# A change to a kernel

A Trainium2 kernel in Tile. Each change is traced through the code before it is run; then its result is given, and at the end why.

## The inputs

From the reference program:

~~~python
D_MODEL = 2048
BATCH = 1
SEQ = 256
DEPTH = 1
CHUNK = 64
Q_BLOCK = 128
ATT_HEADS = 4
ATT_HEAD_DIM = 128
ATT_V_DIM = 2 * ATT_HEAD_DIM
ATT_WIDTH = ATT_HEADS * ATT_V_DIM
ROPE_THETA = 10000.0
CONV_CH = D_MODEL - ATT_WIDTH
CONV_WIDTH = 31
QK_COLS = ATT_HEADS * 2 * ATT_HEAD_DIM
IN_COLS = 2 * QK_COLS + ATT_WIDTH + 2 * CONV_CH
MIX_WIDTH = ATT_WIDTH + CONV_CH
FFN_HIDDEN = int(math.ceil(8 * D_MODEL / 3 / 256) * 256)
EPS = 1e-6
LN_EPS = 1e-5
kernel_name = "hybrid_diffattn_conformerconv_block"
_drawn_inputs = setup_inputs
def setup_inputs(seed: int = 0) -> dict:
    key = jax.random.key(seed)
    ks = jax.random.split(key, 20)
    f32 = jnp.float32
    L = DEPTH
    d = ATT_HEAD_DIM
    nrm = lambda k, shape, s: jax.random.normal(k, shape, f32) * s
    return {
        "x": jax.random.normal(ks[0], (BATCH, SEQ, D_MODEL), f32),
        "norm1_g": 1.0 + nrm(ks[1], (L, D_MODEL), 0.02),
        "w_in": nrm(ks[2], (L, D_MODEL, IN_COLS), D_MODEL ** -0.5),
        "q_norm_g": 1.0 + nrm(ks[3], (L, d), 0.02),
        "k_norm_g": 1.0 + nrm(ks[4], (L, d), 0.02),
        "lambda_q1": nrm(ks[5], (L, d), 0.1),
        "lambda_k1": nrm(ks[6], (L, d), 0.1),
        "lambda_q2": nrm(ks[7], (L, d), 0.1),
        "lambda_k2": nrm(ks[8], (L, d), 0.1),
        "subln_g": 1.0 + nrm(ks[9], (L, ATT_V_DIM), 0.02),
        "conv_w": nrm(ks[10], (L, CONV_WIDTH, 1, CONV_CH), CONV_WIDTH ** -0.5),
        "conv_b": nrm(ks[11], (L, CONV_CH), 0.02),
        "conv_ln_g": 1.0 + nrm(ks[12], (L, CONV_CH), 0.02),
        "conv_ln_b": nrm(ks[13], (L, CONV_CH), 0.02),
        "w_out": nrm(ks[14], (L, MIX_WIDTH, D_MODEL), MIX_WIDTH ** -0.5),
        "norm2_g": 1.0 + nrm(ks[15], (L, D_MODEL), 0.02),
        "w_gate": nrm(ks[16], (L, D_MODEL, FFN_HIDDEN), D_MODEL ** -0.5),
        "w_up": nrm(ks[17], (L, D_MODEL, FFN_HIDDEN), D_MODEL ** -0.5),
        "w_down": nrm(ks[18], (L, FFN_HIDDEN, D_MODEL), FFN_HIDDEN ** -0.5),
    }
def setup_inputs(seed=0):
    import zlib
    import numpy as np
    out = dict(_drawn_inputs(seed))
    spreads = {}
    factors = {'norm1_g': 2.857,
     'q_norm_g': 5.88,
     'k_norm_g': 5.66,
     'lambda_k2': 3.823,
     'subln_g': 5.333,
     'conv_b': 3.369,
     'conv_ln_g': 6.362,
     'conv_ln_b': 7.004,
     'norm2_g': 4.373}
    for name, (base, spread) in spreads.items():
        noise = np.random.default_rng([zlib.crc32(name.encode()), seed]).standard_normal(out[name].shape)
        drawn = base * np.exp(spread * noise) if base else spread * noise
        out[name] = __import__('jax').numpy.asarray(drawn.astype(out[name].dtype))
    for name, factor in factors.items():
        out[name] = (out[name] * factor).astype(out[name].dtype)
    return out
~~~

## The kernel

This version passes the check below.

~~~python
import math
from collections import deque
from contextlib import ExitStack
import numpy as np
import concourse.bass as bass
import concourse.tile as tile
from concourse import mybir
from concourse.masks import make_identity
from concourse._compat import with_exitstack
F32 = mybir.dt.float32
F32R = mybir.dt.float32r
AF = mybir.ActivationFunctionType
ALU = mybir.AluOpType
AX = mybir.AxisListType
P = 128
D = 2048
S = 256
NM = S // P
CHUNK = 64
H = 4
DH = 128
E = 2 * DH
CC = 1024
NCT = CC // P
W = 31
FF = 5632
KD = D // P
N = 512
EPS = 1e-6
LN_EPS = 1e-5
LAMBDA_INIT = 0.8 - 0.6 * math.exp(0.0)
THETA = 10000.0
MASKED = -3.0e38
ROWS = (("norm1_g", "g1", KD), ("norm2_g", "g2", KD), ("subln_g", "sg", 2),
        ("conv_b", "cb", NCT), ("conv_ln_g", "lg", NCT), ("conv_ln_b", "lb", NCT))
VECS = ("q_norm_g", "k_norm_g", "lambda_q1", "lambda_k1", "lambda_q2", "lambda_k2")
NR = sum(n for _, _, n in ROWS)
AT = {key: sum(n for _, _, n in ROWS[:i]) for i, (_, key, _) in enumerate(ROWS)}
NK = 2
WARM = 14
DEBUG = 1
AHEAD = 3
RAW_BUFS = 5
AUX = 4
HL_BUFS = 4
KTILE_US = 1.29
TAP_US = 0.396
LO_US = 0.568
FGROUPS = (6, 5)
def rope_constants():
    inv = np.float32(THETA) ** (-np.arange(0, DH, 2, dtype=np.float32) / np.float32(DH))
    ang = np.arange(S, dtype=np.float32)[:, None] * inv[None, :].astype(np.float32)
    c, s = np.cos(ang), np.sin(ang)
    return np.ascontiguousarray(
        np.stack([np.concatenate([c, c], -1), np.concatenate([-s, s], -1)], 1).astype(np.float32)
    )
@with_exitstack
def tile_block(
    ctx: ExitStack,
    tc: tile.TileContext,
    x, w_in, conv_w, w_out, w_gate, w_up, w_down, gains, vecs, rope, out,
):
    nc = tc.nc
    PSUM = bass.MemoryType.PSUM
    act, dve, pool, pe, sp = nc.scalar, nc.vector, nc.gpsimd, nc.tensor, nc.sync
    const = ctx.enter_context(tc.tile_pool(name="const", bufs=1))
    lhs = ctx.enter_context(tc.tile_pool(name="lhs", bufs=KD))
    wp = ctx.enter_context(tc.tile_pool(name="wp", bufs=4))
    small = ctx.enter_context(tc.tile_pool(name="small", bufs=4))
    prestack = ExitStack()
    pre = prestack.enter_context(tc.tile_pool(name="pre", bufs=2))
    acc_ps = ctx.enter_context(tc.tile_pool(name="acc", bufs=4, space=PSUM))
    aux_ps = ctx.enter_context(tc.tile_pool(name="aux", bufs=AUX, space=PSUM))
    h = [const.tile([P, D], F32, tag=f"h{m}", name=f"h{m}") for m in range(NM)]
    ident = const.tile([P, P], F32, tag="ident", name="ident")
    make_identity(nc, ident)
    neghalf = const.tile([P, 8], F32, tag="neghalf", name="neghalf")
    pool.memset(neghalf, -0.5)
    warm = aux_ps.tile([P, N], F32, tag="aux", name="ps_warm")
    for _ in range(WARM):
        pe.transpose(warm[:, :P], ident, ident)
    rows = const.tile([NR, P], F32, tag="rows", name="rows")
    act.dma_start(out=rows, in_=gains)
    act.copy(small.tile([P, 8], F32, tag="rsq", name="first"), neghalf)
    cols = const.tile([P, NR], F32, tag="cols", name="cols")
    def gain_columns():
        ps = aux_ps.tile([P, N], F32, tag="aux", name="ps_cols")
        pe.transpose(ps[:, :NR], rows, ident[:NR, :NR])
        act.copy(cols, ps[:, :NR])
    def col(key, k):
        return cols[:, AT[key] + k : AT[key] + k + 1]
    cw = const.tile([P, NCT, W], F32, tag="cw", name="cw")
    gcs = {}
    neg_lam = const.tile([P, 1], F32, tag="neg_lam", name="neg_lam")
    cw_rows = [pre.tile([W, N], F32, tag="va", name="cw_rows") for _ in range(CC // N)]
    rt = pre.tile([P, NM, 2, DH], F32, tag="vb", name="rt")
    gb = pre.tile([P, 2, DH], F32, tag="p1", name="gb")
    lamv = pre.tile([P, 4, DH], F32, tag="vc", name="lamv")
    for i in range(CC // N):
        pool.dma_start(out=cw_rows[i], in_=conv_w.rearrange("o w i c -> (o w i) c")[:, i * N : (i + 1) * N])
    for t, v in ((gb, vecs[:2]), (lamv, vecs[2:])):
        pool.dma_start(out=t, in_=v.rearrange("(o v) d -> o v d", o=1).to_broadcast(list(t.shape)))
    pool.dma_start(out=rt, in_=rope.rearrange("(m p) c d -> p m c d", p=P))
    def late_constants():
        pw = aux_ps.tile([P, N], F32, tag="aux", name="ps_cw")
        for ct in range(NCT):
            pe.transpose(pw[:, ct * W : (ct + 1) * W], cw_rows[ct * P // N][:, ct * P % N : ct * P % N + P], ident[:W, :W])
        act.copy(cw.rearrange("p c w -> p (c w)"), pw[:, : NCT * W])
        yield
        pool.tensor_scalar(cols[:, AT["sg"] : AT["sg"] + 2], cols[:, AT["sg"] : AT["sg"] + 2],
                           1.0 - LAMBDA_INIT, 0.0, ALU.mult, ALU.add)
        pool.tensor_scalar(gb[:, 0, :], gb[:, 0, :], 1.0 / math.sqrt(DH), 0.0, ALU.mult, ALU.add)
        hd = DH // 2
        for i, key in enumerate("qk"):
            for m in range(NM):
                t = const.tile([P, 2, DH], F32, tag=f"gcs{key}{m}", name=f"gcs{key}{m}")
                pool.tensor_tensor(t[:, 0, :], rt[:, m, 0, :], gb[:, i, :], ALU.mult)
                pool.tensor_tensor(t[:, 1, :hd], rt[:, m, 1, :hd], gb[:, i, hd:], ALU.mult)
                pool.tensor_tensor(t[:, 1, hd:], rt[:, m, 1, hd:], gb[:, i, :hd], ALU.mult)
                gcs[key, m] = t
        lp = pre.tile([P, 2, DH], F32, tag="att", name="lp")
        for i in range(2):
            pool.tensor_tensor(lp[:, i, :], lamv[:, 2 * i, :], lamv[:, 2 * i + 1, :], ALU.mult)
        for _ in range(4):
            yield
        ls = const.tile([P, 2], F32, tag="ls", name="ls")
        dve.tensor_reduce(ls, lp, AX.X, ALU.add)
        yield
        le = const.tile([P, 2], F32, tag="le", name="le")
        act.activation(le, ls, AF.Exp)
        pool.tensor_tensor(neg_lam, le[:, 1:2], le[:, 0:1], ALU.subtract)
        pool.tensor_scalar(neg_lam, neg_lam, 1.0, -LAMBDA_INIT, ALU.mult, ALU.add)
    def rsqrt_mean(dst, ss, n, eps):
        k = dst.shape[-1]
        t = small.tile([P, 8], F32, tag="rsq", name="rsq")
        pool.tensor_scalar(t[:, :k], ss, 1.0 / n, eps, ALU.mult, ALU.add)
        pool.tensor_tensor(dst, t[:, :k], neghalf[:, :k], ALU.pow)
    def lhs_pair(pfx, k):
        hi = lhs.tile([P, S], F32R, tag="lhi", name=f"{pfx}hi{k}")
        lo = lhs.tile([P, S], F32R, tag="llo", name=f"{pfx}lo{k}")
        return hi, lo
    def split_scaled(pair, src, scale):
        hi, lo = pair
        act.activation(hi, src, AF.Copy, scale=scale)
        dve.scalar_tensor_tensor(lo, src, scale, hi.bitcast(F32), ALU.mult, ALU.subtract)
    running = []
    def start(gen):
        running.append(gen)
    def resume():
        for g in list(running):
            if next(g, StopIteration) is StopIteration:
                running.remove(g)
    def lag(n):
        for _ in range(n):
            yield
    held = [0]
    def room(n, hold=0):
        while held[0] + n > AUX:
            yield
        held[0] += hold
    side = deque()
    credit = [0.0]
    def spend(us):
        credit[0] -= us
    def run_side():
        credit[0] = min(credit[0] + KTILE_US, KTILE_US)
        while side and credit[0] > 0:
            us, fn = side.popleft()
            spend(us)
            fn()
    chunks = []
    before = {}
    def block(w, c0, ks, xs, done=None, bkey=None, first=True, last=True):
        ks = list(ks)
        bkey = bkey if bkey is not None else ("b", len(chunks))
        for i in range(0, len(ks), NK):
            part = ks[i : i + NK]
            end = i + NK >= len(ks)
            chunks.append(dict(w=w, k0=part[0], nk=len(part), c0=c0, xs=xs, bkey=bkey,
                               first=first and i == 0, last=last and end, done=done if end else None))
    def split_chunk(fine, w, k0, nk, c0, **_):
        raw = wp.tile([P, NK, N], F32, tag="raw", name="raw", bufs=RAW_BUFS)
        parts = [(c0, N)] if isinstance(c0, int) else c0
        o = 0
        for c, n in parts:
            sp.dma_start(out=raw[:, :nk, o : o + n],
                         in_=w[k0 * P : (k0 + nk) * P, c : c + n].rearrange("(k p) n -> p k n", p=P))
            o += n
        hi = wp.tile([P, NK, N], F32R, tag="whi", name="whi", bufs=HL_BUFS)
        lo = wp.tile([P, NK, N], F32R, tag="wlo", name="wlo", bufs=HL_BUFS)
        step = 1 if fine else nk
        for j in range(0, nk, step):
            js = slice(j, j + step)
            act.copy(hi[:, js, :], raw[:, js, :])
            dve.tensor_tensor(lo[:, js, :], raw[:, js, :], hi[:, js, :].bitcast(F32), ALU.subtract)
        spend(LO_US * nk)
        return hi, lo
    def operand(xs, k):
        while (pair := xs(k)) is None:
            if DEBUG: print("late", k, len(side))
            while side:
                side.popleft()[1]()
            resume()
        return pair
    accs = {}
    def multiply(c, hi, lo):
        key = c["bkey"]
        if c["first"]:
            accs[key] = [acc_ps.tile([P, N], F32, tag="acc", name="acc") for _ in range(NM)]
        ps = accs[key]
        nk = c["nk"]
        for j in range(nk):
            xhi, xlo = operand(c["xs"], c["k0"] + j)
            for m in range(NM):
                ms = slice(m * P, (m + 1) * P)
                pe.matmul(ps[m], xhi[:, ms], hi[:, j, :], start=c["first"] and j == 0, stop=False)
                pe.matmul(ps[m], xlo[:, ms], hi[:, j, :], start=False, stop=False)
        resume()
        run_side()
        for m in range(NM):
            ms = slice(m * P, (m + 1) * P)
            for j in range(nk):
                xhi, _ = operand(c["xs"], c["k0"] + j)
                pe.matmul(ps[m], xhi[:, ms], lo[:, j, :], start=False, stop=c["last"] and j == nk - 1)
        resume()
        run_side()
        if c["done"]:
            start(c["done"](ps))
    def run_chunks():
        ready = deque()
        n = len(chunks)
        i = 0
        for t in range(n):
            while i < min(n, t + 1 + lead(t)):
                if i in before:
                    before[i]()
                ready.append(split_chunk(i < 2, **chunks[i]))
                i += 1
            multiply(chunks[t], *ready.popleft())
        while running:
            resume()
    xT = {}
    rstd1 = [const.tile([P, 1], F32, tag=f"rstd1_{m}", name=f"rstd1_{m}") for m in range(NM)]
    ss1 = [small.tile([P, KD // NK], F32, tag=f"ss1_{m}", name=f"ss1_{m}", bufs=1) for m in range(NM)]
    def square_sum(src, accum, **kw):
        junk = pre.tile([P, N], F32, tag="junk", name="junk", bufs=1)
        act.activation(junk[:, : src.shape[-1]], src, AF.Square, accum_out=accum, **kw)
    def x_load(c):
        cs = slice(c * NK * P, (c + 1) * NK * P)
        for m in range(NM):
            sp.dma_start(out=h[m][:, cs], in_=x[m * P : (m + 1) * P, cs])
    def x_chunk(c):
        for k in range(c * NK, (c + 1) * NK):
            ps = aux_ps.tile([P, N], F32, tag="aux", name="ps_x")
            for m in range(NM):
                pe.transpose(ps[:, m * P : (m + 1) * P], h[m][:, k * P : (k + 1) * P], ident)
            xT[k] = lhs_pair("x", k)
            split_scaled(xT[k], ps[:, :S], col("g1", k))
    def x_squares():
        for c in range(KD // NK):
            while len(xT) < (c + 1) * NK:
                yield
            for m in range(NM):
                square_sum(h[m][:, c * NK * P : (c + 1) * NK * P], ss1[m][:, c : c + 1])
            yield
        for m in range(NM):
            ss = small.tile([P, 1], F32, tag="ss1", name="ss1")
            dve.tensor_reduce(ss, ss1[m], AX.X, ALU.add)
            rsqrt_mean(rstd1[m], ss, D, EPS)
    NB = N // P
    HN = N // 2
    upad = [pre.tile([P, NB, S + W - 1], F32, tag=f"upad{b}", name=f"upad{b}", bufs=1) for b in range(CC // N)]
    for b in range(CC // N):
        pool.memset(upad[b][:, :, : W - 1], 0.0)
    y = pre.tile([P, NCT, S], F32, tag="y", name="y", bufs=1)
    def glu_done(b, ps):
        yield
        sig = []
        for m in range(NM):
            sig.append(pre.tile([P, HN], F32, tag="p1", name="sig"))
            act.activation(sig[m], ps[m][:, :HN], AF.Sigmoid, scale=rstd1[m])
        yield from lag(2)
        us = []
        for m in range(NM):
            u = pre.tile([P, HN], F32, tag="wt", name="u", bufs=4)
            dve.scalar_tensor_tensor(u, ps[m][:, HN:], rstd1[m], sig[m], ALU.mult, ALU.mult)
            us.append(u)
        spend(0.25)
        yield from lag(3)
        yield from room(1)
        pt = aux_ps.tile([P, 2, S], F32, tag="aux", name="ps_u")
        for j in range(2):
            for m in range(NM):
                pe.transpose(pt[:, j, m * P : (m + 1) * P], us[m][:, j * P : (j + 1) * P], ident)
        c0 = 2 * b
        act.copy(upad[c0 // NB][:, c0 % NB : c0 % NB + 2, W - 1 :], pt)
        yield
        for ct in (c0, c0 + 1):
            act.activation(y[:, ct, :], upad[ct // NB][:, ct % NB, :S], AF.Identity,
                           bias=col("cb", ct), scale=cw[:, ct, :1])
        for k in range(1, W):
            for ct in (c0, c0 + 1):
                side.append((TAP_US, lambda k=k, ct=ct: tap(k, ct)))
        if b % 2:
            side.append((0.0, lambda: start(conv_back(b // 2))))
    def tap(k, ct):
        src = upad[ct // NB][:, ct % NB, k : k + S]
        wk = cw[:, ct, k : k + 1]
        dve.scalar_tensor_tensor(y[:, ct, :], src, wk, y[:, ct, :], ALU.mult, ALU.add)
    ytok = {}
    stats = [small.tile([P, 2, dve.BN_STATS_DIM], F32, tag=f"stats{m}", name=f"stats{m}", bufs=1) for m in range(NM)]
    mixc = {}
    mixa = {}
    def conv_back(b):
        pts = []
        yield from room(2, 2)
        for m in range(NM):
            pt = aux_ps.tile([P, N], F32, tag="aux", name="ps_y")
            for i in range(NB):
                pe.transpose(pt[:, i * P : (i + 1) * P], y[:, b * NB + i, m * P : (m + 1) * P], ident)
            pts.append(pt)
        yield
        for m in range(NM):
            dve.bn_stats(stats[m][:, b, :], pts[m])
            yt = upad[b].rearrange("p c s -> p (c s)")[:, m * N : (m + 1) * N]
            act.copy(yt, pts[m])
            ytok[m, b] = yt
        held[0] -= 2
        spend(0.3)
        if b == 0:
            return
        yield
        lnr, lnb = [], []
        for m in range(NM):
            mv = small.tile([P, 2], F32, tag="mv", name="mv")
            dve.bn_aggr(mv, stats[m].rearrange("p a b -> p (a b)"))
            r = small.tile([P, 1], F32, tag="lnr", name="lnr")
            rsqrt_mean(r, mv[:, 1:2], 1.0, LN_EPS)
            nmr = small.tile([P, 1], F32, tag="lnb", name="lnb")
            pool.tensor_tensor(nmr, mv[:, 0:1], r, ALU.mult)
            pool.tensor_scalar(nmr, nmr, -1.0, 0.0, ALU.mult, ALU.add)
            lnr.append(r)
            lnb.append(nmr)
        yield
        yield
        for b in range(2):
            for m in range(NM):
                act.activation(ytok[m, b], ytok[m, b], AF.Identity, bias=lnb[m], scale=lnr[m])
            yield
        for b in range(2):
            for t in range(NB // 2):
                yield from room(1)
                pt = aux_ps.tile([P, 2, S], F32, tag="aux", name="ps_ln")
                for j in range(2):
                    i = 2 * t + j
                    for m in range(NM):
                        pe.transpose(pt[:, j, m * P : (m + 1) * P], ytok[m, b][:, i * P : (i + 1) * P], ident)
                for j in range(2):
                    ct = b * NB + 2 * t + j
                    z = pre.tile([P, S], F32, tag="z", name="z")
                    act.activation(z, pt[:, j, :], AF.Silu, bias=col("lb", ct), scale=col("lg", ct))
                    hi = pre.tile([P, S], F32R, tag="mchi", name=f"mchi{ct}", bufs=NCT)
                    lo = pre.tile([P, S], F32R, tag="mclo", name=f"mclo{ct}", bufs=NCT)
                    act.copy(hi, z)
                    dve.tensor_tensor(lo, z, hi.bitcast(F32), ALU.subtract)
                    mixc[ct] = (hi, lo)
                spend(0.7)
                yield
    v_sb = [pre.tile([P, H * E], F32, tag=f"v{m}", name=f"v{m}", bufs=1) for m in range(NM)]
    qkT = {key: pre.tile([P, 2 * H, S], F32, tag=f"{key}T", name=f"{key}T", bufs=1) for key in "qk"}
    def qk_done(key, b, ps):
        G = N // DH
        yield
        fs = []
        for m in range(NM):
            ss = small.tile([P, G], F32, tag="ssq", name="ssq")
            for j in range(G):
                square_sum(ps[m][:, j * DH : (j + 1) * DH], ss[:, j : j + 1], scale=rstd1[m])
            f = small.tile([P, G], F32, tag="fq", name="fq")
            rsqrt_mean(f, ss, DH, EPS)
            pool.tensor_scalar(f, f, rstd1[m], 0.0, ALU.mult, ALU.add)
            fs.append(f)
            yield from lag(2)
        for m in range(NM):
            qn = pre.tile([P, G, DH], F32, tag="va", name="qn")
            for j in range(G):
                act.activation(qn[:, j, :], ps[m][:, j * DH : (j + 1) * DH], AF.Copy, scale=fs[m][:, j : j + 1])
            yield from lag(2)
            t1 = pre.tile([P, G, DH], F32, tag="vb", name="t1")
            t2 = pre.tile([P, G, DH], F32, tag="vc", name="t2")
            tab = gcs[key, m]
            hd = DH // 2
            bc = lambda ap, n: ap.unsqueeze(1).to_broadcast([P, G, n])
            dve.tensor_tensor(t1, qn, bc(tab[:, 0, :], DH), ALU.mult)
            dve.tensor_tensor(t2[:, :, :hd], qn[:, :, hd:], bc(tab[:, 1, :hd], hd), ALU.mult)
            dve.tensor_tensor(t2[:, :, hd:], qn[:, :, :hd], bc(tab[:, 1, hd:], hd), ALU.mult)
            dve.tensor_tensor(t1, t1, t2, ALU.add)
            spend(1.65)
            yield from lag(4)
            yield from room(1)
            pt = aux_ps.tile([P, G, P], F32, tag="aux", name="ps_qk")
            for j in range(G):
                pe.transpose(pt[:, j, :], t1[:, j, :], ident)
            act.copy(qkT[key][:, b * G : (b + 1) * G, m * P : (m + 1) * P], pt)
        if key == "q":
            yield
            for hd in (2 * b, 2 * b + 1):
                start(attend_scores(hd))
                yield
                yield
    wTs = {}
    def attend_scores(hd):
        scs = []
        yield from room(2, 2)
        for m in range(NM):
            L = (m + 1) * P
            sc = aux_ps.tile([P, 2, S], F32, tag="aux", name="ps_s")
            for c in range(2):
                g = 2 * hd + c
                pe.matmul(sc[:, c, :L], qkT["q"][:, g, m * P : (m + 1) * P], qkT["k"][:, g, :L],
                          start=True, stop=True)
            scs.append(sc)
        yield from lag(2)
        nmxs, prs, sms = [], [], []
        for m in range(NM):
            L = (m + 1) * P
            sc = scs[m]
            dve.memset(sc[:CHUNK, :, L - CHUNK : L], MASKED)
            nmx = small.tile([P, 2], F32, tag="nmx", name="nmx")
            dve.tensor_reduce(nmx, sc[:, :, :L], AX.X, ALU.max, negate=True)
            nmxs.append(nmx)
        spend(0.1)
        yield from lag(3)
        for m in range(NM):
            L = (m + 1) * P
            pr = pre.tile([P, 2, S], F32, tag="pr", name="pr", bufs=4)
            sm = small.tile([P, 2], F32, tag="sm", name="sm")
            for c in range(2):
                act.activation(pr[:, c, :L], scs[m][:, c, :L], AF.Exp, bias=nmxs[m][:, c : c + 1],
                               accum_out=sm[:, c : c + 1])
            prs.append(pr)
            sms.append(sm)
        held[0] -= 2
        yield from lag(2)
        rs, a1s = [], []
        for m in range(NM):
            r = small.tile([P, 2], F32, tag="r", name="r")
            dve.reciprocal(r, sms[m])
            a1 = small.tile([P, 1], F32, tag="a1", name="a1")
            pool.tensor_tensor(a1, r[:, 1:2], neg_lam, ALU.mult)
            rs.append(r)
            a1s.append(a1)
        spend(0.3)
        yield from lag(2)
        p1s = []
        for m in range(NM):
            L = (m + 1) * P
            p1 = pre.tile([P, S], F32, tag="p1", name="p1")
            act.activation(p1[:, :L], prs[m][:, 1, :L], AF.Copy, scale=a1s[m])
            p1s.append(p1)
        yield from lag(2)
        wts = []
        for m in range(NM):
            L = (m + 1) * P
            wt = pre.tile([P, S], F32, tag="wt", name="wt", bufs=4)
            dve.scalar_tensor_tensor(wt[:, :L], prs[m][:, 0, :L], rs[m][:, 0:1], p1s[m][:, :L], ALU.mult, ALU.add)
            wts.append(wt)
        spend(0.4)
        yield from lag(4)
        yield from room(1)
        pt = aux_ps.tile([P, 3, P], F32, tag="aux", name="ps_wt")
        pe.transpose(pt[:, 0, :], wts[0][:, :P], ident)
        pe.transpose(pt[:, 1, :], wts[1][:, :P], ident)
        pe.transpose(pt[:, 2, :], wts[1][:, P:], ident)
        wT = qkT["q"][:, 2 * hd : 2 * hd + 2, :].rearrange("p g s -> p (g s)")[:, : 3 * P].rearrange("p (k s) -> p k s", k=3)
        act.copy(wT, pt)
        wTs[hd] = wT
    def v_done(b, ps):
        yield
        for m in range(NM):
            act.activation(v_sb[m][:, b * N : (b + 1) * N], ps[m], AF.Copy, scale=rstd1[m])
        yield
        for hd in (2 * b, 2 * b + 1):
            start(attend_values(hd))
            yield
    def attend_values(hd):
        while hd not in wTs:
            yield
        wT = wTs.pop(hd)
        rs, atts = [], []
        yield from room(1, 1)
        o = aux_ps.tile([P, NM, E], F32, tag="aux", name="ps_o")
        for m in range(NM):
            for k in range(m + 1):
                pe.matmul(o[:, m, :], wT[:, (0 if m == 0 else 1 + k), :], v_sb[k][:, hd * E : (hd + 1) * E],
                          start=k == 0, stop=k == m)
        yield
        for m in range(NM):
            ss = small.tile([P, 1], F32, tag="sso", name="sso")
            square_sum(o[:, m, :], ss)
            r = small.tile([P, 1], F32, tag="ro", name="ro")
            rsqrt_mean(r, ss, E, EPS)
            rs.append(r)
        yield
        yield
        for m in range(NM):
            at_ = pre.tile([P, E], F32, tag="att", name="att")
            act.activation(at_, o[:, m, :], AF.Copy, scale=rs[m])
            atts.append(at_)
        held[0] -= 1
        yield
        yield from room(1)
        pt = aux_ps.tile([P, 2, S], F32, tag="aux", name="ps_at")
        for e in range(2):
            for m in range(NM):
                pe.transpose(pt[:, e, m * P : (m + 1) * P], atts[m][:, e * P : (e + 1) * P], ident)
        for e in range(2):
            mixa[2 * hd + e] = lhs_pair("a", 2 * hd + e) if hd >= 2 else tuple(
                pre.tile([P, S], F32R, tag=t, name=t, bufs=4) for t in ("mahi", "malo"))
            split_scaled(mixa[2 * hd + e], pt[:, e, :], col("sg", e))
        spend(-0.9)
    hT = {}
    ss2 = [const.tile([P, 4], F32, tag=f"ss2_{m}", name=f"ss2_{m}") for m in range(NM)]
    rstd2 = [const.tile([P, 1], F32, tag=f"rstd2_{m}", name=f"rstd2_{m}") for m in range(NM)]
    def out_done(n, ps):
        cs = slice(n * N, (n + 1) * N)
        for m in range(NM):
            dve.tensor_tensor(h[m][:, cs], h[m][:, cs], ps[m], ALU.add)
        yield
        for t in range(N // P):
            k = n * (N // P) + t
            yield from room(1)
            pt = aux_ps.tile([P, N], F32, tag="aux", name="ps_h")
            for m in range(NM):
                pe.transpose(pt[:, m * P : (m + 1) * P], h[m][:, k * P : (k + 1) * P], ident)
            hT[k] = lhs_pair("h", k)
            split_scaled(hT[k], pt[:, :S], col("g2", k))
            if t % 2:
                yield
        for m in range(NM):
            square_sum(h[m][:, cs], ss2[m][:, n : n + 1])
        if n == D // N - 1:
            yield
            for m in range(NM):
                ss = small.tile([P, 1], F32, tag="ssh", name="ssh")
                dve.tensor_reduce(ss, ss2[m], AX.X, ALU.add)
                rsqrt_mean(rstd2[m], ss, D, EPS)
            yield
            yield
            prestack.close()
            ffn["pool"] = ctx.enter_context(tc.tile_pool(name="ffn", bufs=1))
    ffn = {}
    actT = {}
    sil = {}
    def silu_done(ps):
        yield
        for m in range(NM):
            sil[m] = ffn["pool"].tile([P, N], F32, tag="sil", name="sil", bufs=4)
            act.activation(sil[m], ps[m], AF.Silu, scale=rstd2[m])
    def up_done(j, ps):
        fp = ffn["pool"]
        yield
        aa = []
        for m in range(NM):
            a = fp.tile([P, N], F32, tag="a", name="a", bufs=4)
            dve.scalar_tensor_tensor(a, ps[m], rstd2[m], sil[m], ALU.mult, ALU.mult)
            aa.append(a)
        yield
        for t in range(N // P // 2):
            pt = aux_ps.tile([P, 2, S], F32, tag="aux", name="ps_a")
            for i in range(2):
                for m in range(NM):
                    c = (2 * t + i) * P
                    pe.transpose(pt[:, i, m * P : (m + 1) * P], aa[m][:, c : c + P], ident)
            hi = fp.tile([P, 2, S], F32R, tag="ahi", name="ahi", bufs=FGROUPS[0] * 2)
            lo = fp.tile([P, 2, S], F32R, tag="alo", name="alo", bufs=FGROUPS[0] * 2)
            act.copy(hi, pt)
            dve.tensor_tensor(lo, pt, hi.bitcast(F32), ALU.subtract)
            for i in range(2):
                actT[j * (N // P) + 2 * t + i] = (hi[:, i, :], lo[:, i, :])
            yield
    def down_done(g, n, ps):
        cs = slice(n * N, (n + 1) * N)
        for m in range(NM):
            dve.tensor_tensor(h[m][:, cs], h[m][:, cs], ps[m], ALU.add)
            if g == len(FGROUPS) - 1:
                sp.dma_start(out=out[m * P : (m + 1) * P, cs], in_=h[m][:, cs])
        yield
    QC, KC, VC, AC, GC = 0, 1024, 2048, 3072, 4096
    fx, fh, fa = xT.get, hT.get, actT.get
    fm = lambda k: mixa.get(k) if k < 8 else mixc.get(k - 8)
    for b in range(CC // HN):
        block(w_in, [(GC + b * HN, HN), (AC + b * HN, HN)], range(KD), fx, lambda ps, b=b: glu_done(b, ps))
    for b in range(2):
        block(w_in, KC + b * N, range(KD), fx, lambda ps, b=b: qk_done("k", b, ps))
        block(w_in, QC + b * N, range(KD), fx, lambda ps, b=b: qk_done("q", b, ps))
    for b in range(2):
        block(w_in, VC + b * N, range(KD), fx, lambda ps, b=b: v_done(b, ps))
    for ks, first, last in ((range(0, 4), True, False), (range(4, 8), False, False), (range(8, 16), False, True)):
        for n in range(2):
            block(w_out, n * N, ks, fm, (lambda ps, n=n: out_done(n, ps)) if last else None,
                  bkey=("o", n), first=first, last=last)
    for n in range(2, 4):
        block(w_out, n * N, range(16), fm, lambda ps, n=n: out_done(n, ps))
    j0 = 0
    for g, nb in enumerate(FGROUPS):
        for j in range(j0, j0 + nb):
            block(w_gate, j * N, range(KD), fh, silu_done)
            block(w_up, j * N, range(KD), fh, lambda ps, j=j: up_done(j, ps))
        for n in range(D // N):
            block(w_down, n * N, range(j0 * 4, (j0 + nb) * 4), fa, lambda ps, g=g, n=n: down_done(g, n, ps))
        j0 += nb
    XC = KD // NK
    lead = lambda t: 1 if t < XC else AHEAD
    def x_first(c):
        if c + 1 < XC:
            x_load(c + 1)
        x_chunk(c)
    for c in range(XC):
        before[c] = lambda c=c: x_first(c)
    before[0] = lambda: (x_load(0), gain_columns(), x_first(0))
    before[2] = lambda: (x_first(2), start(x_squares()))
    before[5] = lambda: (x_first(5), start(late_constants()))
    run_chunks()
_FLAT = {"x": (S, D), "w_in": (D, 5120), "conv_w": (1, W, 1, CC), "w_out": (D, D), "w_gate": (D, FF),
         "w_up": (D, FF), "w_down": (FF, D)}
def kernel(**inputs):
    import concourse.bacc as _bacc
    from concourse.bass_utils import run_bass_kernel_spmd as _run
    nc = _bacc.Bacc("TRN2", target_bir_lowering=False, num_devices=1)
    arrays, args = {}, []
    given = {name: np.asarray(inputs[name]).reshape(shape) for name, shape in _FLAT.items()}
    given["gains"] = np.concatenate([np.asarray(inputs[name]).reshape(n, P) for name, _, n in ROWS])
    given["vecs"] = np.concatenate([np.asarray(inputs[name]).reshape(1, DH) for name in VECS])
    given["rope"] = rope_constants()
    for name, a in given.items():
        a = np.ascontiguousarray(a)
        arrays[f"in_{name}_dram"] = a
        args.append(nc.dram_tensor(f"in_{name}_dram", a.shape, mybir.dt.from_np(a.dtype), kind="ExternalInput").ap())
    args.append(nc.dram_tensor("out_0_dram", (S, D), F32, kind="ExternalOutput").ap())
    with tile.TileContext(nc) as tc, tc.manual_schedule():
        tile_block(tc, *args)
    r = _run(nc, [arrays], core_ids=[0])
    return np.asarray(r.results[0]["out_0_dram"]).reshape(1, S, D)
~~~

## The check

Each version is built for the chip and then run in the instruction-level simulator with its race detector on. The run must end, and the outputs must be finite and agree with the reference within bounds. A version can fail by a data race, a semaphore race, a deadlock, NaN or inf, wrong values, a read of memory that it has not written, or a refusal by the build. The simulator fills memory that was never written with NaN and refuses most reads of bytes that still belong to an earlier tile. Tile gives a tile its slot at its first write; tiles of one tag take their slots in the order in which the code first writes them, while other ready work may be reordered; a deadlock over slots is found when the kernel is built. The race detector takes semaphore waits and drains, with what follows from them, as order. Queue order serves between TensorE's matmuls and transposes, except in the row-tile case below; on another engine it does not order a compute instruction's write after an earlier compute instruction's read, whatever the distance. It also counts as data races, when nothing orders them, two engines on one PSUM bank and 32-partition quadrant, reads included; two matmuls from different row tiles of one tiling mode into one bank and quadrant; and two Pool instructions in which different Q7 cores both read or both write the same 16 partitions, the cores being counted from each operand's start partition. A wait on an engine's compute instruction covers its earlier compute instructions. Most reads of SBUF or PSUM bytes last written under another tensor's name are refused, padding included.

## Change 1, to the kernel above

~~~diff
--- before.py
+++ after.py
@@ -170,14 +170,14 @@
             fn()
     chunks = []
     before = {}
-    def block(w, c0, ks, xs, done=None, bkey=None, first=True, last=True):
+    def block(w, c0, ks, xs, done=None, bkey=None, first=True, last=True, spare=False):
         ks = list(ks)
         bkey = bkey if bkey is not None else ("b", len(chunks))
         for i in range(0, len(ks), NK):
             part = ks[i : i + NK]
             end = i + NK >= len(ks)
             chunks.append(dict(w=w, k0=part[0], nk=len(part), c0=c0, xs=xs, bkey=bkey,
-                               first=first and i == 0, last=last and end, done=done if end else None))
+                               first=first and i == 0, last=last and end, done=done if end else None, spare=spare))
     def split_chunk(fine, w, k0, nk, c0, **_):
         raw = wp.tile([P, NK, N], F32, tag="raw", name="raw", bufs=RAW_BUFS)
         parts = [(c0, N)] if isinstance(c0, int) else c0
@@ -202,11 +202,20 @@
                 side.popleft()[1]()
             resume()
         return pair
+    now=[0]
+    def ev(*a):
+        print('EV',now[0],*a,'held',held[0],'side',len(side))
     accs = {}
     def multiply(c, hi, lo):
         key = c["bkey"]
         if c["first"]:
-            accs[key] = [acc_ps.tile([P, N], F32, tag="acc", name="acc") for _ in range(NM)]
+            if c["spare"]:
+                while held[0] + NM > AUX:
+                    resume()
+                held[0] += NM
+                accs[key] = [aux_ps.tile([P, N], F32, tag="aux", name="acc") for _ in range(NM)]
+            else:
+                accs[key] = [acc_ps.tile([P, N], F32, tag="acc", name="acc") for _ in range(NM)]
         ps = accs[key]
         nk = c["nk"]
         for j in range(nk):
@@ -236,6 +245,7 @@
                     before[i]()
                 ready.append(split_chunk(i < 2, **chunks[i]))
                 i += 1
+            now[0]=t
             multiply(chunks[t], *ready.popleft())
         while running:
             resume()
@@ -274,6 +284,7 @@
         pool.memset(upad[b][:, :, : W - 1], 0.0)
     y = pre.tile([P, NCT, S], F32, tag="y", name="y", bufs=1)
     def glu_done(b, ps):
+        ev('glu_done',b)
         yield
         sig = []
         for m in range(NM):
@@ -312,6 +323,7 @@
     mixc = {}
     mixa = {}
     def conv_back(b):
+        ev('conv_back',b)
         pts = []
         yield from room(2, 2)
         for m in range(NM):
@@ -364,53 +376,58 @@
                     act.copy(hi, z)
                     dve.tensor_tensor(lo, z, hi.bitcast(F32), ALU.subtract)
                     mixc[ct] = (hi, lo)
+                    ev('mixc',ct)
                 spend(0.7)
                 yield
     v_sb = [pre.tile([P, H * E], F32, tag=f"v{m}", name=f"v{m}", bufs=1) for m in range(NM)]
     qkT = {key: pre.tile([P, 2 * H, S], F32, tag=f"{key}T", name=f"{key}T", bufs=1) for key in "qk"}
     def qk_done(key, b, ps):
-        G = N // DH
-        yield
-        fs = []
-        for m in range(NM):
-            ss = small.tile([P, G], F32, tag="ssq", name="ssq")
-            for j in range(G):
-                square_sum(ps[m][:, j * DH : (j + 1) * DH], ss[:, j : j + 1], scale=rstd1[m])
-            f = small.tile([P, G], F32, tag="fq", name="fq")
-            rsqrt_mean(f, ss, DH, EPS)
-            pool.tensor_scalar(f, f, rstd1[m], 0.0, ALU.mult, ALU.add)
-            fs.append(f)
-            yield from lag(2)
-        for m in range(NM):
-            qn = pre.tile([P, G, DH], F32, tag="va", name="qn")
-            for j in range(G):
-                act.activation(qn[:, j, :], ps[m][:, j * DH : (j + 1) * DH], AF.Copy, scale=fs[m][:, j : j + 1])
-            yield from lag(2)
-            t1 = pre.tile([P, G, DH], F32, tag="vb", name="t1")
-            t2 = pre.tile([P, G, DH], F32, tag="vc", name="t2")
-            tab = gcs[key, m]
-            hd = DH // 2
-            bc = lambda ap, n: ap.unsqueeze(1).to_broadcast([P, G, n])
-            dve.tensor_tensor(t1, qn, bc(tab[:, 0, :], DH), ALU.mult)
-            dve.tensor_tensor(t2[:, :, :hd], qn[:, :, hd:], bc(tab[:, 1, :hd], hd), ALU.mult)
-            dve.tensor_tensor(t2[:, :, hd:], qn[:, :, :hd], bc(tab[:, 1, hd:], hd), ALU.mult)
-            dve.tensor_tensor(t1, t1, t2, ALU.add)
-            spend(1.65)
-            yield from lag(4)
-            yield from room(1)
-            pt = aux_ps.tile([P, G, P], F32, tag="aux", name="ps_qk")
-            for j in range(G):
-                pe.transpose(pt[:, j, :], t1[:, j, :], ident)
-            act.copy(qkT[key][:, b * G : (b + 1) * G, m * P : (m + 1) * P], pt)
+        ev('qk_done',key,b)
+        for m in range(NM):
+            yield
+            start(qk_rows(key, b, m, ps[m]))
+            yield
         if key == "q":
-            yield
+            while not all((k, b, m) in placed for k in "qk" for m in range(NM)):
+                yield
             for hd in (2 * b, 2 * b + 1):
                 start(attend_scores(hd))
-                yield
-                yield
+                yield from lag(4)
+    placed = set()
+    def qk_rows(key, b, m, ps):
+        G = N // DH
+        ss = small.tile([P, G], F32, tag="ssq", name="ssq")
+        for j in range(G):
+            square_sum(ps[:, j * DH : (j + 1) * DH], ss[:, j : j + 1], scale=rstd1[m])
+        f = small.tile([P, G], F32, tag="fq", name="fq")
+        rsqrt_mean(f, ss, DH, EPS)
+        pool.tensor_scalar(f, f, rstd1[m], 0.0, ALU.mult, ALU.add)
+        yield from lag(2)
+        qn = pre.tile([P, G, DH], F32, tag="va", name="qn")
+        for j in range(G):
+            act.activation(qn[:, j, :], ps[:, j * DH : (j + 1) * DH], AF.Copy, scale=f[:, j : j + 1])
+        yield from lag(2)
+        t1 = pre.tile([P, G, DH], F32, tag="vb", name="t1")
+        t2 = pre.tile([P, G, DH], F32, tag="vc", name="t2")
+        tab = gcs[key, m]
+        hd = DH // 2
+        bc = lambda ap, n: ap.unsqueeze(1).to_broadcast([P, G, n])
+        dve.tensor_tensor(t1, qn, bc(tab[:, 0, :], DH), ALU.mult)
+        dve.tensor_tensor(t2[:, :, :hd], qn[:, :, hd:], bc(tab[:, 1, :hd], hd), ALU.mult)
+        dve.tensor_tensor(t2[:, :, hd:], qn[:, :, :hd], bc(tab[:, 1, hd:], hd), ALU.mult)
+        dve.tensor_tensor(t1, t1, t2, ALU.add)
+        spend(1.65)
+        yield from lag(4)
+        yield from room(1)
+        pt = aux_ps.tile([P, G, P], F32, tag="aux", name="ps_qk")
+        for j in range(G):
+            pe.transpose(pt[:, j, :], t1[:, j, :], ident)
+        act.copy(qkT[key][:, b * G : (b + 1) * G, m * P : (m + 1) * P], pt)
+        placed.add((key, b, m))
     wTs = {}
     def attend_scores(hd):
         scs = []
+        yield
         yield from room(2, 2)
         for m in range(NM):
             L = (m + 1) * P
@@ -475,7 +492,9 @@
         wT = qkT["q"][:, 2 * hd : 2 * hd + 2, :].rearrange("p g s -> p (g s)")[:, : 3 * P].rearrange("p (k s) -> p k s", k=3)
         act.copy(wT, pt)
         wTs[hd] = wT
+        ev('wT',hd)
     def v_done(b, ps):
+        ev('v_done',b)
         yield
         for m in range(NM):
             act.activation(v_sb[m][:, b * N : (b + 1) * N], ps[m], AF.Copy, scale=rstd1[m])
@@ -487,6 +506,7 @@
         while hd not in wTs:
             yield
         wT = wTs.pop(hd)
+        ev('av start',hd)
         rs, atts = [], []
         yield from room(1, 1)
         o = aux_ps.tile([P, NM, E], F32, tag="aux", name="ps_o")
@@ -518,14 +538,18 @@
             mixa[2 * hd + e] = lhs_pair("a", 2 * hd + e) if hd >= 2 else tuple(
                 pre.tile([P, S], F32R, tag=t, name=t, bufs=4) for t in ("mahi", "malo"))
             split_scaled(mixa[2 * hd + e], pt[:, e, :], col("sg", e))
+            ev('mixa',2*hd+e)
         spend(-0.9)
     hT = {}
     ss2 = [const.tile([P, 4], F32, tag=f"ss2_{m}", name=f"ss2_{m}") for m in range(NM)]
     rstd2 = [const.tile([P, 1], F32, tag=f"rstd2_{m}", name=f"rstd2_{m}") for m in range(NM)]
     def out_done(n, ps):
+        ev('out_done',n)
         cs = slice(n * N, (n + 1) * N)
         for m in range(NM):
             dve.tensor_tensor(h[m][:, cs], h[m][:, cs], ps[m], ALU.add)
+        if n == 2:
+            held[0] -= NM
         yield
         for t in range(N // P):
             k = n * (N // P) + t
@@ -597,11 +621,10 @@
     for b in range(2):
         block(w_in, VC + b * N, range(KD), fx, lambda ps, b=b: v_done(b, ps))
     for ks, first, last in ((range(0, 4), True, False), (range(4, 8), False, False), (range(8, 16), False, True)):
-        for n in range(2):
+        for n in range(3):
             block(w_out, n * N, ks, fm, (lambda ps, n=n: out_done(n, ps)) if last else None,
-                  bkey=("o", n), first=first, last=last)
-    for n in range(2, 4):
-        block(w_out, n * N, range(16), fm, lambda ps, n=n: out_done(n, ps))
+                  bkey=("o", n), first=first, last=last, spare=n == 2)
+    block(w_out, 3 * N, range(16), fm, lambda ps: out_done(3, ps))
     j0 = 0
     for g, nb in enumerate(FGROUPS):
         for j in range(j0, j0 + nb):
~~~

### Trace

1. The hunks in order.
- `block` and the chunk dict gain `spare`; `split_chunk` swallows it through `**_`.
- `now` and `ev` only print.
- `multiply`: a spare block takes two accumulators from tag "aux" and adds 2 to `held`.
- `qk_done` is split into `qk_rows` generators, one per m (tags ssq, fq, va, vb, vc, aux), plus a `placed` set.
- Heads start 4 resumes apart, and `attend_scores` gains a leading `yield`.
- `out_done(2)` subtracts 2 from `held`.
- w_out blocks: n=0,1,2 run interleaved, with n=2 spare; n=3 runs whole.

2. Chunk numbers. GLU is 0-31, k0 32-39, q0 40-47, k1 48-55, q1 56-63, V 64-79. The w_out parts are 80-85 (k 0-3), 86-91 (k 4-7), 92-103 (k 8-15, four chunks per n) and 104-111 for n=3. Each chunk calls `resume` twice.

3. PSUM banks. "acc" has 4 and "aux" has 4, 8 in all, and [P,512] fp32 is one bank. n=0 and n=1 take all four acc tiles and n=2 takes two aux tiles. n=3 takes acc slots freed by the adds of `out_done(0)`, emitted around chunk 96, well before chunk 104. Each group owns its bank, so its `start=` clears no other group's bits. `first` is true only for the first part, and `stop` falls on the last. Accumulation over k 0-15 is complete for n=0,1,2, since `accs[key]` is kept under `("o", n)`.

4. Can the spare pair starve others of aux slots? It is taken at chunk 84 after `while held[0] + NM > AUX: resume()`. Every holder releases without first asking for more room: `conv_back` after one yield, `attend_scores` after its exps, `attend_values` after `at_`. So the loop ends. With the pair held, `room(2, 2)` still passes at held 2, and `room(1)` tiles are evacuated in the step that fills them. `held[0] -= NM` follows the DVE adds that read the pair, so the count falls after the last reader is emitted. `up_done`, which asks for no room, runs when held is 0.

5. The `lhs` pool has 16 slots per tag. Heads 2 and 3 take 4 pairs (a4-a7) after V finishes with x. `out_done(0..2)` adds 12 h pairs, total 16. h12-h15 come from `out_done(3)`, after n=3 has read a4-a7 at chunks 106-107. The count fits exactly.

6. Rows of `qk_done`, counted from r1 after the block ends. Row 0 starts in r2, with squares r3, qn r5, t1 r7, transpose r11. Row 1 is at r5, r7, r9, r13. Tag vb has 2 slots and holds both t1 tiles; the next block's first t1 is 16 resumes later. Tag va: qn0 is read at r7 before qn1 is written. The acc tiles are last read at r7, before the block after next reuses them. fq and ssq, 4 slots each, hold at most two.

7. Does a head read q or k before it is written? `placed.add` follows `act.copy(qkT...)`, and the heads wait for all four entries of the same b. `wT` overwrites q groups 2hd and 2hd+1 only after that head's scores have read them, and q1's rows write groups 4-7 only. Tile's tracked dependencies supply the waits.

8. Overlapping heads. Head 2 starts at r14 after q1, with scores r16, exp r21, r r23, p1 r25, wt r27, wT r31. Head 3 is four later: r20, r25, r27, r29, r31, r35. pr and wt have 4 slots for two heads. p1 has 2, and head 2's pair is read at r27, before r29. Nothing runs short.

9. `attend_values` for heads 0 and 1 meets this overlap. `v_done(0)` first runs at r17 and starts head 0 in r19. At r20 head 3's scores raise held to 4, so head 0 is refused. At r21 head 2 releases two; head 0 enters (held 3) and head 1 enters in the same resume (held 4). Both then write `at_` at r24, yet tag "att" has 2 slots and head 0's transposes come only at r25. Is that a slot deadlock?

10. ScalarE waits at head 1's `at_` for head 0's transposes on TensorE. What TensorE runs before those is chunk 76's first matmuls, whose hi and lo were issued at chunk 73, ahead of the blocked write. The transposes also need an aux slot: live are head 3's two score tiles and head 1's `o`, while head 0's `o` has been read. One slot is free. TensorE proceeds, att frees, ScalarE continues. It is a stall, not a cycle.

11. It would become a cycle if `conv_back` claimed two aux slots at r25, ahead of head 0. Net credit per chunk is about 2.58 - 1.14 = 1.44 us against 0.396 per tap. 120 taps plus the row costs put `conv_back(0)` near chunk 50, and the next 120 put `conv_back(1)` near chunk 90. Neither is near chunk 76.

12. Heads 2 and 3 in `attend_values`: `v_done(1)` starts them at r35 and r36, and wT[3] exists by r35. Their holds come one resume apart and their `at_` writes likewise, with head 2's transposes first. The spare pair arrives after these at r41, leaving held at most 3 at any such room check.

13. Late mixc at chunk 92: `operand` drains `side` and resumes. `conv_back(1)` takes 2 beside the spare 2, evacuates, and goes on. No other generator holds then. `prestack.close()` still follows every pre-pool user, since n=3 needs all mixa and mixc, and `silu_done` comes later.

14. Legality: the new accumulators are ordinary PSUM matmul outputs read by DVE with one PSUM input, which the Trainium skill's PSUM page allows. The matmuls into the new accumulators are all full 128 rows, so no row-tile collision arises from them.

15. Weighing: the riskiest access is the second pair of `at_` tiles at r24, closed by head 0's transposes standing on TensorE behind only already-fed matmuls. The spare pair is closed by the `held` count. A pass is expected, with a slot deadlock as the remaining risk.

Verdict before the run: it passes the check (chance of passing: 82 in 100).

### Result

The version passed the check.

## Why change 1 passed

A near version deadlocked:

~~~text
DeadlockException: Deadlock detected!
Tile p1_1943 (needed by I-1944, InstActivation from kernel.py::476) is waiting for a slot of tag 'p1' (without tag= or offset=, a tile's tag is its name) of pool 'pre' (bufs=2); all of that tag's slots are held by p1_1939, p1_1941.
Tile raw_2101 (needed by I-2102, InstDMACopy from kernel.py::186) is waiting for a slot of tag 'raw' (without tag= or offset=, a tile's tag is its name) of pool 'wp' (bufs=5); all of that tag's slots are held by raw_1962, raw_1994, raw_2018, raw_2056, raw_2078.
If the tiles on a line above must be live at the same time, raise bufs= for their tag or give some of them another tag.
[cut]
~~~

From that version to this one:

~~~diff
--- before.py
+++ after.py
@@ -389,4 +389,6 @@
             yield
         if key == "q":
+            while not all((k, b, m) in placed for k in "qk" for m in range(NM)):
+                yield
             for hd in (2 * b, 2 * b + 1):
                 start(attend_scores(hd))
@@ -426,6 +428,4 @@
     def attend_scores(hd):
         scs = []
-        while not all((key, hd // 2, m) in placed for key in "qk" for m in range(NM)):
-            yield
         yield
         yield from room(2, 2)
~~~

The tightest place is tag "p1": `p1 = pre.tile([P, S], F32, tag="p1", name="p1")` has 2 slots in `pre`, and one head fills both. Head 3 must therefore write its pair after head 2's `wt` operations.

Here `qk_done` waits on `placed` before starting either head, and `yield from lag(4)` then really separates them. After q1, head 2's p1 falls at r25 and its wt at r27; head 3's p1 falls at r29.

In the near version the starts came at about r5 and r9, but both generators waited inside `attend_scores` until row 1 was placed at r13. They left in the same resume, `room(2, 2)` admitted both (2 + 2 = 4), and both reached p1 at r23.

The message fits: `p1_1943` finds its slots held by `p1_1939` and `p1_1941`, likely the other head's pair. Their readers come two resumes later on VectorE. The likely cycle is that ScalarE stops at p1, a later chunk's `act.copy(hi...)` stands behind it, and that chunk's `lo` subtraction stands on VectorE ahead of the `wt` operations. `raw_2101` waits as a consequence.

The rule that slots are given in first-write order comes from the stated check, and the message names the tag that ran out. That ScalarE and VectorE run their queues in order is stated by the Trainium skill's page "TensorE: Matmul & The Clock Gate".

On a chip. No chip run of this version is shown, and a pass in the simulator leaves that open.

The trace in hindsight. Step 8 decided it: its p1 at r25, wt at r27 and next p1 at r29 recount correctly, and the near version's message confirms that p1 is the tag that breaks. Steps 9 and 10 also recount: both `at_` pairs at r24, head 0's transposes at r25, chunk 76 split at t=73, one aux slot free. The pass settles that doubt and the spare pair's. Step 11 rested on an estimate of when `conv_back` starts; the pass shows no deadlock, but not those chunk numbers.

To carry over. When generators are started at staggered resumes, check whether a shared wait inside them brings them back into step. Then compare the first writes of each tag with the emission of the reads that free its slots.
